# Three-term split matmuls accumulated in one 256-column PSUM group, with simpler evictions in every `mm3` projection

A Trainium2 kernel in Tile, reviewed for correctness before it was run.

## The reference

~~~python
import jax, jax.numpy as jnp
from jax import lax
import numpy as np
D_MODEL = 2048
BATCH = 1
SEQ = 256
DEPTH = 1
CHUNK = 64
HG_HEADS = 8
HG_DK = 128
HG_DV = 128
HG_WIDTH = HG_HEADS * HG_DV
AT_HEADS = 16
AT_DH = 64
AT_WIDTH = AT_HEADS * AT_DH
LEFT_CHUNKS = 8
BAND = (LEFT_CHUNKS + 1) * CHUNK
REL_CLIP = 256
N_REL = 2 * REL_CLIP + 1
D_FF = 4 * D_MODEL
N_BRANCH = 2
EPS = 1e-6
D_IN = 4 * HG_WIDTH + 3 * AT_WIDTH + N_BRANCH * D_MODEL
SPLIT_POINTS = (HG_WIDTH, 2 * HG_WIDTH, 3 * HG_WIDTH, 4 * HG_WIDTH,
                4 * HG_WIDTH + AT_WIDTH, 4 * HG_WIDTH + 2 * AT_WIDTH, 4 * HG_WIDTH + 3 * AT_WIDTH)
def rms_norm(x, w):
    xf = x.astype(jnp.float32)
    y = xf * lax.rsqrt(jnp.mean(xf * xf, axis=-1, keepdims=True) + EPS)
    return (y * w.astype(jnp.float32)).astype(x.dtype)
def hgrn2_scan(q, k, v, log_g):
    B, H, T, DK = q.shape
    DV = v.shape[-1]
    nc = T // CHUNK
    def to_chunks(a):
        return a.reshape(B, H, nc, CHUNK, a.shape[-1]).transpose(2, 0, 1, 3, 4)
    causal = jnp.tril(jnp.ones((CHUNK, CHUNK), dtype=bool))
    def step(S, inp):
        qc, kc, vc, gc = inp
        b = jnp.cumsum(gc, axis=2)
        o_inter = jnp.einsum('bhtk,bhkv->bhtv', qc * jnp.exp(b), S)
        diff = b[:, :, :, None, :] - b[:, :, None, :, :]
        decay = jnp.exp(jnp.where(causal[:, :, None], diff, -jnp.inf))
        scores = jnp.einsum('bhtk,bhtsk,bhsk->bhts', qc, decay, kc)
        o_intra = jnp.einsum('bhts,bhsv->bhtv', scores, vc)
        b_last = b[:, :, -1:, :]
        S_new = jnp.exp(b_last[:, :, 0, :])[..., None] * S + jnp.einsum(
            'bhsk,bhsv->bhkv', kc * jnp.exp(b_last - b), vc)
        return S_new, o_inter + o_intra
    S0 = jnp.zeros((B, H, DK, DV), jnp.float32)
    _, o = lax.scan(step, S0, (to_chunks(q), to_chunks(k), to_chunks(v), to_chunks(log_g)))
    return o.transpose(1, 2, 0, 3, 4).reshape(B, H, T, DV)
def chunk_band_attention(q, k, v, rel_bias):
    B, H, T, Dh = q.shape
    nc = T // CHUNK
    pad = LEFT_CHUNKS * CHUNK
    kp = jnp.pad(k, ((0, 0), (0, 0), (pad, 0), (0, 0)))
    vp = jnp.pad(v, ((0, 0), (0, 0), (pad, 0), (0, 0)))
    idx = (jnp.arange(nc) * CHUNK)[:, None] + jnp.arange(BAND)[None, :]
    kb = kp[:, :, idx, :]
    vb = vp[:, :, idx, :]
    qc = q.reshape(B, H, nc, CHUNK, Dh)
    valid = idx >= pad
    t = jnp.arange(CHUNK)
    j = jnp.arange(BAND)
    rel = t[:, None] + pad - j[None, :]
    rel_idx = jnp.clip(rel, -REL_CLIP, REL_CLIP) + REL_CLIP
    bias = rel_bias[:, rel_idx].astype(jnp.float32)
    s = jnp.einsum('bhnqd,bhnkd->bhnqk', qc, kb).astype(jnp.float32) * (Dh ** -0.5) + bias[:, None]
    s = jnp.where(valid[:, None, :], s, -jnp.inf)
    p = jax.nn.softmax(s, axis=-1).astype(v.dtype)
    o = jnp.einsum('bhnqk,bhnkd->bhnqd', p, vb)
    return o.reshape(B, H, T, Dh)
def mixer_block(u, w_in, lb, hg_norm_w, rel_bias, w_branch_a, w_branch_b, w_out):
    B, T, _ = u.shape
    z = u @ w_in
    hq, hf, hi, hg, aq, ak, av, gates = jnp.split(z, SPLIT_POINTS, axis=-1)
    def to_heads(a, h):
        return a.reshape(B, T, h, -1).transpose(0, 2, 1, 3)
    f = jax.nn.sigmoid(hf.astype(jnp.float32))
    g = lb + (1.0 - lb) * f
    log_g = jnp.log(g)
    kk = 1.0 - g
    q = jax.nn.silu(hq.astype(jnp.float32)) * (HG_DK ** -0.5)
    o = hgrn2_scan(to_heads(q, HG_HEADS), to_heads(kk, HG_HEADS),
                   to_heads(hi.astype(jnp.float32), HG_HEADS), to_heads(log_g, HG_HEADS))
    o = o.transpose(0, 2, 1, 3)
    o = rms_norm(o, hg_norm_w) * jax.nn.silu(hg.reshape(B, T, HG_HEADS, HG_DV).astype(jnp.float32))
    y_a = o.reshape(B, T, HG_WIDTH).astype(u.dtype)
    ya = chunk_band_attention(to_heads(aq, AT_HEADS), to_heads(ak, AT_HEADS),
                              to_heads(av, AT_HEADS), rel_bias)
    y_b = ya.transpose(0, 2, 1, 3).reshape(B, T, AT_WIDTH)
    gate_a, gate_b = jnp.split(jax.nn.sigmoid(gates), 2, axis=-1)
    merged = gate_a * (y_a @ w_branch_a) + gate_b * (y_b @ w_branch_b)
    return merged @ w_out
def first_inputs(seed: int = 0) -> dict:
    key = jax.random.key(seed)
    ks = jax.random.split(key, 13)
    f32 = jnp.float32
    x = jax.random.normal(ks[0], (BATCH, SEQ, D_MODEL), f32)
    w_in = jax.random.normal(ks[1], (DEPTH, D_MODEL, D_IN), f32) * D_MODEL ** -0.5
    lb_logits = jax.random.normal(ks[2], (DEPTH + 1, HG_WIDTH), f32)
    hg_norm_w = 1.0 + 0.02 * jax.random.normal(ks[3], (DEPTH, HG_DV), f32)
    rel_bias = 0.1 * jax.random.normal(ks[4], (DEPTH, AT_HEADS, N_REL), f32)
    w_branch_a = jax.random.normal(ks[5], (DEPTH, HG_WIDTH, D_MODEL), f32) * HG_WIDTH ** -0.5
    w_branch_b = jax.random.normal(ks[6], (DEPTH, AT_WIDTH, D_MODEL), f32) * AT_WIDTH ** -0.5
    w_out = jax.random.normal(ks[7], (DEPTH, D_MODEL, D_MODEL), f32) * D_MODEL ** -0.5
    norm_mix_w = 1.0 + 0.02 * jax.random.normal(ks[8], (DEPTH, D_MODEL), f32)
    norm_mlp_w = 1.0 + 0.02 * jax.random.normal(ks[9], (DEPTH, D_MODEL), f32)
    w_up = jax.random.normal(ks[10], (DEPTH, D_MODEL, D_FF), f32) * D_MODEL ** -0.5
    w_down = jax.random.normal(ks[11], (DEPTH, D_FF, D_MODEL), f32) * D_FF ** -0.5
    norm_final_w = 1.0 + 0.02 * jax.random.normal(ks[12], (D_MODEL,), f32)
    return {"x": x, "w_in": w_in, "lb_logits": lb_logits, "hg_norm_w": hg_norm_w,
            "rel_bias": rel_bias, "w_branch_a": w_branch_a, "w_branch_b": w_branch_b,
            "w_out": w_out, "norm_mix_w": norm_mix_w, "norm_mlp_w": norm_mlp_w,
            "w_up": w_up, "w_down": w_down, "norm_final_w": norm_final_w}
def first_block(x, w_in, lb_logits, hg_norm_w, rel_bias, w_branch_a, w_branch_b, w_out,
              norm_mix_w, norm_mlp_w, w_up, w_down, norm_final_w):
    lb_all = jnp.cumsum(jax.nn.softmax(lb_logits.astype(jnp.float32), axis=0), axis=0)
    h = x
    for l in range(DEPTH):
        h = h + mixer_block(rms_norm(h, norm_mix_w[l]), w_in[l], lb_all[l], hg_norm_w[l],
                            rel_bias[l], w_branch_a[l], w_branch_b[l], w_out[l])
        u = rms_norm(h, norm_mlp_w[l])
        h = h + jnp.square(jax.nn.relu(u @ w_up[l])) @ w_down[l]
    return rms_norm(h, norm_final_w)
GRID_W = 64
GM_GROUPS = 8
GM_HEAD = 128
GM_WIDTH = GM_GROUPS * GM_HEAD
CHUNK_2 = 128
NA_HEADS = 16
NA_HEAD_DIM = 64
NA_WIDTH = NA_HEADS * NA_HEAD_DIM
NA_KR = 8
NA_KC = 16
IN_COLS = 2 * GM_WIDTH + 3 * NA_WIDTH + N_BRANCH * D_MODEL
D_FF_2 = 5504
CONV_W = 3
RMS_EPS = 1e-6
LN_EPS = 1e-5
NEG_INF = -1e30
def rms_norm_2(x, g):
    xf = x.astype(jnp.float32)
    y = xf * lax.rsqrt(jnp.mean(xf * xf, axis=-1, keepdims=True) + RMS_EPS)
    return (y * g.astype(jnp.float32)).astype(x.dtype)
def gmlp_branch(uv, ln_g, ln_b, w_s, b_s):
    b, t, _ = uv.shape
    uv = jax.nn.gelu(uv)
    u, v = jnp.split(uv, 2, axis=-1)
    vf = v.astype(jnp.float32)
    mu = jnp.mean(vf, axis=-1, keepdims=True)
    var = jnp.mean(jnp.square(vf - mu), axis=-1, keepdims=True)
    v = ((vf - mu) * lax.rsqrt(var + LN_EPS) * ln_g.astype(jnp.float32)
         + ln_b.astype(jnp.float32)).astype(u.dtype)
    v = v.reshape(b, t // CHUNK_2, CHUNK_2, GM_GROUPS, GM_HEAD)
    mixed = jnp.einsum('gpq,bnqgc->bnpgc', w_s, v) + b_s.T[None, None, :, :, None]
    return u * mixed.reshape(b, t, GM_WIDTH)
def neighbourhood_attn(q, k, v, rpb):
    b, t, _ = q.shape
    rows = t // GRID_W
    kr = min(NA_KR, rows)
    def to_grid(z):
        return z.reshape(b, rows, GRID_W, NA_HEADS, NA_HEAD_DIM).transpose(0, 3, 1, 2, 4)
    qg, kg, vg = to_grid(q), to_grid(k), to_grid(v)
    r = jnp.arange(rows)
    row_start = jnp.clip(r - kr // 2, 0, rows - kr)
    row_idx = row_start[:, None] + jnp.arange(kr)[None, :]
    k_blk = kg[:, :, row_idx]
    v_blk = vg[:, :, row_idx]
    c = jnp.arange(GRID_W)
    col_start = jnp.clip(c - NA_KC // 2, 0, GRID_W - NA_KC)
    in_win = (c[None, :] >= col_start[:, None]) & (c[None, :] < col_start[:, None] + NA_KC)
    dr_i = (row_idx - r[:, None]) + (NA_KR - 1)
    dc_i = jnp.clip(c[None, :] - c[:, None], -(NA_KC - 1), NA_KC - 1) + (NA_KC - 1)
    bias = rpb.astype(jnp.float32)[:, dr_i[:, None, :, None], dc_i[None, :, None, :]]
    bias = jnp.where(in_win[None, None, :, None, :], bias, NEG_INF)
    scale = NA_HEAD_DIM ** -0.5
    s = jnp.einsum('bhrcd,bhrikd->bhrcik', qg.astype(jnp.float32),
                   k_blk.astype(jnp.float32)) * scale + bias[None]
    p = jax.nn.softmax(s.reshape(b, NA_HEADS, rows, GRID_W, kr * GRID_W), axis=-1)
    p = p.reshape(b, NA_HEADS, rows, GRID_W, kr, GRID_W)
    o = jnp.einsum('bhrcik,bhrikd->bhrcd', p, v_blk.astype(jnp.float32))
    return o.transpose(0, 2, 3, 1, 4).reshape(b, t, NA_WIDTH).astype(q.dtype)
def mixer_block_2(x, g_norm, w_in, ln_g, ln_b, w_s, b_s, rpb, w_branch, w_out):
    h = rms_norm_2(x, g_norm)
    proj = h @ w_in
    uv, qkv, gates = jnp.split(proj, [2 * GM_WIDTH, 2 * GM_WIDTH + 3 * NA_WIDTH], axis=-1)
    q, k, v = jnp.split(qkv, 3, axis=-1)
    y_a = gmlp_branch(uv, ln_g, ln_b, w_s, b_s)
    y_b = neighbourhood_attn(q, k, v, rpb)
    g_a, g_b = jnp.split(jax.nn.sigmoid(gates), 2, axis=-1)
    merged = g_a * (y_a @ w_branch[:GM_WIDTH]) + g_b * (y_b @ w_branch[GM_WIDTH:])
    return x + merged @ w_out
def conv_ffn(x, g_norm, w_up, conv_k, conv_b, w_down):
    h = rms_norm_2(x, g_norm)
    up = h @ w_up
    t = up.shape[1]
    pad = jnp.pad(up, ((0, 0), (1, 1), (0, 0)))
    up = (pad[:, :t] * conv_k[0] + pad[:, 1:t + 1] * conv_k[1]
          + pad[:, 2:t + 2] * conv_k[2] + conv_b)
    gate, val = jnp.split(up, 2, axis=-1)
    return x + (jax.nn.silu(gate) * val) @ w_down
def second_inputs(seed: int = 0) -> dict:
    key = jax.random.key(seed)
    ks = jax.random.split(key, 17)
    f32 = jnp.float32
    n = lambda k, s: jax.random.normal(k, s, f32)
    return {
        "x": n(ks[0], (BATCH, SEQ, D_MODEL)),
        "norm_mix": 1.0 + 0.1 * n(ks[1], (DEPTH, D_MODEL)),
        "w_in": n(ks[2], (DEPTH, D_MODEL, IN_COLS)) * D_MODEL ** -0.5,
        "gm_ln_g": 1.0 + 0.1 * n(ks[3], (DEPTH, GM_WIDTH)),
        "gm_ln_b": 0.01 * n(ks[4], (DEPTH, GM_WIDTH)),
        "gm_w_s": n(ks[5], (DEPTH, GM_GROUPS, CHUNK_2, CHUNK_2)) * CHUNK_2 ** -0.5,
        "gm_b_s": 1.0 + 0.1 * n(ks[6], (DEPTH, GM_GROUPS, CHUNK_2)),
        "na_rpb": 0.5 * n(ks[7], (DEPTH, NA_HEADS, 2 * NA_KR - 1, 2 * NA_KC - 1)),
        "w_branch": n(ks[8], (DEPTH, GM_WIDTH + NA_WIDTH, D_MODEL)) * GM_WIDTH ** -0.5,
        "w_out": n(ks[9], (DEPTH, D_MODEL, D_MODEL)) * D_MODEL ** -0.5,
        "norm_ffn": 1.0 + 0.1 * n(ks[10], (DEPTH, D_MODEL)),
        "w_up": n(ks[11], (DEPTH, D_MODEL, 2 * D_FF_2)) * D_MODEL ** -0.5,
        "conv_k": n(ks[12], (DEPTH, CONV_W, 2 * D_FF_2)) * CONV_W ** -0.5,
        "conv_b": 0.01 * n(ks[13], (DEPTH, 2 * D_FF_2)),
        "w_down": n(ks[14], (DEPTH, D_FF_2, D_MODEL)) * D_FF_2 ** -0.5,
        "norm_final": 1.0 + 0.1 * n(ks[15], (D_MODEL,)),
    }
def second_block(x, norm_mix, w_in, gm_ln_g, gm_ln_b, gm_w_s, gm_b_s, na_rpb, w_branch, w_out,
              norm_ffn, w_up, conv_k, conv_b, w_down, norm_final):
    for l in range(DEPTH):
        x = mixer_block_2(x, norm_mix[l], w_in[l], gm_ln_g[l], gm_ln_b[l], gm_w_s[l], gm_b_s[l],
                        na_rpb[l], w_branch[l], w_out[l])
        x = conv_ffn(x, norm_ffn[l], w_up[l], conv_k[l], conv_b[l], w_down[l])
    return rms_norm_2(x, norm_final)
def setup_inputs(seed=0):
    out = dict(first_inputs(seed))
    for name, value in second_inputs(seed + 1).items():
        if name != "x":
            out[name + "_2"] = value
    return out
def reference(
    x, w_in, lb_logits, hg_norm_w, rel_bias, w_branch_a, w_branch_b, w_out, norm_mix_w,
    norm_mlp_w, w_up, w_down, norm_final_w, norm_mix_2, w_in_2, gm_ln_g_2, gm_ln_b_2, gm_w_s_2,
    gm_b_s_2, na_rpb_2, w_branch_2, w_out_2, norm_ffn_2, w_up_2, conv_k_2, conv_b_2, w_down_2,
    norm_final_2,
):
    x = first_block(
        x, w_in, lb_logits, hg_norm_w, rel_bias, w_branch_a, w_branch_b, w_out, norm_mix_w,
        norm_mlp_w, w_up, w_down, norm_final_w,
    )
    return second_block(
        x, norm_mix_2, w_in_2, gm_ln_g_2, gm_ln_b_2, gm_w_s_2, gm_b_s_2, na_rpb_2, w_branch_2,
        w_out_2, norm_ffn_2, w_up_2, conv_k_2, conv_b_2, w_down_2, norm_final_2,
    )
_drawn_inputs = setup_inputs
def setup_inputs(seed=0):
    import zlib
    import numpy as np
    out = dict(_drawn_inputs(seed))
    spreads = {}
    factors = {'hg_norm_w': 6.794,
     'rel_bias': 5.947,
     'norm_mix_w': 4.459,
     'gm_ln_b_2': 8.0,
     'conv_b_2': 8.0,
     'norm_mlp_w': 8.0}
    for name, (base, spread) in spreads.items():
        noise = np.random.default_rng([zlib.crc32(name.encode()), seed]).standard_normal(out[name].shape)
        drawn = base * np.exp(spread * noise) if base else spread * noise
        out[name] = __import__('jax').numpy.asarray(drawn.astype(out[name].dtype))
    for name, factor in factors.items():
        out[name] = (out[name] * factor).astype(out[name].dtype)
    return out
~~~

## The kernel before

This version passed the check below.

Parts that the change does not touch are left out, as marked.

~~~python
import numpy as np
from contextlib import ExitStack
import concourse.bass as bass
import concourse.tile as tile
from concourse import mybir
F32 = mybir.dt.float32
F32R = mybir.dt.float32r
U8 = mybir.dt.uint8
AF = mybir.ActivationFunctionType
ALU = mybir.AluOpType
PSUM = bass.MemoryType.PSUM
P = 128
T = 256
D = 2048
KT = D // P
NFF1 = 8192 // P
NFF2 = 5504 // P
EPS = 1e-6
LN_EPS = 1e-5
NEG = -1e30
GATES_AHEAD = 8
HALF = 1024
CHUNK = 8
FF2_CHUNKS = [7, 7, 7, 7, 7, 8]
CV = {}
# ... lines 26 to 31 left out
CV_W = _at
# ... lines 33 to 35 left out
class Builder:
    AHEAD = 3
    DMA_AHEAD = 6
    def __init__(self, ctx, tc, io):
        self.tc, self.nc, self.io = tc, tc.nc, io
        pool = lambda name, bufs, **k: ctx.enter_context(tc.tile_pool(name=name, bufs=bufs, **k))
# ... lines 42 to 61 left out
    def big(self, s, dt=F32, shape=(P, 8, T)):
        return self.big_p.tile(list(shape), dt, tag="big", name=self.name(s))
    def h4(self, s, shape):
        return self.h4_p.tile(list(shape), F32, tag="h4", name=self.name(s))
    def mid(self, s, shape=(P, 512)):
        return self.mid_p.tile(list(shape), F32, tag="mid", name=self.name(s))
    def t256(self, s):
        return self.t_p.tile([P, T], F32, tag="t", name=self.name(s))
    def col(self, s, n=2):
        return self.s_p.tile([P, n], F32, tag="s", name=self.name(s))
    def sm(self, s):
        return self.sm_p.tile([P, 512], F32, tag="sm", name=self.name(s))
# ... lines 74 to 76 left out
    def parts(self, name, n):
        return [self.big_p.tile([P, 4, 2, T], F32R, tag="big", name=self.name(name)) for _ in range(n // 4)]
    def split(self, hi, lo, src, scale=None):
        nc = self.nc
        if scale is None:
            nc.scalar.activation(hi, src, AF.Copy)
            nc.vector.tensor_tensor(lo, src, hi.bitcast(F32), ALU.subtract)
        else:
            nc.scalar.activation(hi, src, AF.Copy, scale=scale)
            nc.vector.scalar_tensor_tensor(out=lo, in0=src, scalar=scale, in1=hi.bitcast(F32),
                                           op0=ALU.mult, op1=ALU.subtract)
    def split_x(self, tiles, m, src, scale=None, n=1):
        t, j = tiles[m // 4], m % 4
        if n == 1:
            self.split(t[:, j, 0, :], t[:, j, 1, :], src, scale)
        else:
            self.split(t[:, j : j + n, 0, :], t[:, j : j + n, 1, :], src, scale)
    def add(self, x):
        self.prog.append(x)
    def mm3(self, out, wh, wl, x, start, stop):
        nc = self.nc
        both = x.rearrange("p a t -> p (a t)")
        if stop:
            nc.tensor.matmul(out[:, :T], lhsT=wl, rhs=x[:, 0, :], start=False, stop=False)
            nc.tensor.matmul(out, lhsT=wh, rhs=both, start=start, stop=True)
        else:
            nc.tensor.matmul(out, lhsT=wh, rhs=both, start=start, stop=False)
            nc.tensor.matmul(out[:, :T], lhsT=wl, rhs=x[:, 0, :], start=False, stop=False)
    def unit_b(self, arr, u, x, evict, delay=1):
        box = {}
        def emit(i):
            def go(wh, wl):
                if i == 0:
                    box["ps"] = self.mm_p.tile([P, 512], F32, tag="mm", name=self.name("mm"))
                ps = box["ps"]
                for j in range(8):
                    kt = 8 * i + j
                    w = slice(j * P, (j + 1) * P)
                    self.mm3(ps, wh[:, w], wl[:, w], x(kt), kt == 0, kt == 15)
                if i == 1:
                    self.later(delay, lambda: evict(ps))
            return go
        return [Half(arr[2 * u + i], HALF, emit(i)) for i in range(2)]
    def units(self, units, wave=0):
        for i in range(2):
            for u in units[:wave]:
                self.add(u[i])
        for u in units[wave:]:
            self.add(u[0])
            self.add(u[1])
    def unit_a(self, arr, u, x, evict, delay=1):
        box = {}
        def emit(i):
            def go(wh, wl):
                nc = self.nc
                if i == 0:
                    box["ps"] = [self.mm_p.tile([P, 512], F32, tag="mm", name=self.name("mma")) for _ in range(2)]
                for j in range(2):
# ... lines 135 to 137 left out
                    for tt in range(2):
                        ps = box["ps"][tt]
                        ts = slice(tt * P, (tt + 1) * P)
                        nc.tensor.matmul(ps, lhsT=xt[:, 0, ts], rhs=wh[:, w], start=kt == 0, stop=False)
                        nc.tensor.matmul(ps, lhsT=xt[:, 1, ts], rhs=wh[:, w], start=False, stop=False)
                        nc.tensor.matmul(ps, lhsT=xt[:, 0, ts], rhs=wl[:, w], start=False, stop=kt == 15)
                if i == 7:
                    self.later(delay, lambda: evict(box["ps"]))
# ... lines 146 to 148 left out
    def unit_branch(self, arr, m, xa, xb, evict, before):
        def emit(i, x):
            def go(wh, wl):
                before(i)
                ps = self.mm_p.tile([P, 512], F32, tag="mm", name=self.name("mmb"))
                for kt in range(8):
                    w = slice(kt * P, (kt + 1) * P)
                    self.mm3(ps, wh[:, w], wl[:, w], x(kt), kt == 0, kt == 7)
                self.later(1, lambda: evict(i, ps))
            return go
        self.add(Half(arr[2 * m], HALF, emit(0, xa)))
        self.add(Half(arr[2 * m + 1], HALF, emit(1, xb)))
    def half_down(self, src, n_k, outs, x, evict):
        def go(wh, wl):
            for oi, m in enumerate(outs):
                ps = self.mm_p.tile([P, 512], F32, tag="mm", name=self.name("mmd"))
                for kt in range(n_k):
                    at = (oi * n_k + kt) * P
                    w = slice(at, at + P)
                    self.mm3(ps, wh[:, w], wl[:, w], x(kt), kt == 0, kt == n_k - 1)
                self.later(1, lambda ps=ps, m=m: evict(m, ps))
        self.add(Half(src, n_k * len(outs) * P, go))
    def joined(self, ps, r=None):
        nc = self.nc
        t, z = self.t256("t"), self.t256("z")
        nc.scalar.activation(t, ps[:, T:], AF.Copy)
        nc.vector.tensor_tensor(z, ps[:, :T], t, ALU.add)
        if r is not None:
            nc.vector.tensor_tensor(z, z, r, ALU.mult)
        return z
    def add_to(self, h, ps):
        self.nc.vector.tensor_tensor(h, ps[:, :T], h, ALU.add)
        self.nc.vector.tensor_tensor(h, ps[:, T:], h, ALU.add)
    def later(self, ticks, fn):
        self.due.append((self.tick + ticks, fn))
    def start_bg(self, gen, period=1.0, phases=1):
        self.bgs.append([gen, period, -1.0, phases, False])
    def step_bg(self):
        for b in list(self.bgs):
            if b[2] >= 0 and b[2] // b[1] != (b[2] - 1) // b[1]:
                if next(b[0], self) is self:
                    self.bgs.remove(b)
                b[4] = b[3] == 2
            b[2] += 1
    def step_bg_second(self):
        for b in list(self.bgs):
            if b[4]:
                b[4] = False
                if next(b[0], self) is self:
                    self.bgs.remove(b)
    def drain_bg(self):
        while self.bgs:
            self.flush(self.tick + 1)
            for b in list(self.bgs):
                if next(b[0], self) is self:
                    self.bgs.remove(b)
    def flush(self, tick):
        self.active = [g for g in self.active if next(g, self) is not self]
        now = [fn for at, fn in self.due if at <= tick]
        self.due = [d for d in self.due if d[0] > tick]
        for fn in now:
            g = fn()
            if g is not None and next(g, self) is not self:
                self.active.append(g)
    def run(self):
# ... lines 214 to 216 left out
        def dma(i, part=None):
            if i < len(halves):
                h = halves[i]
                if not part:
                    raws[i] = self.raw_p.tile([P, HALF], F32, tag="raw", name=self.name("raw"))
                s = slice(0, h.n) if part is None else slice(512 * part, 512 * part + 512)
                nc.sync.dma_start(raws[i][:, s], h.src[:, s])
        def prep(i, part=None):
            if i < len(halves):
                if not part:
                    wh = self.w_p.tile([P, HALF], F32R, tag="wh", name=self.name("wh"))
                    wl = self.w_p.tile([P, HALF], F32R, tag="wl", name=self.name("wl"))
                    parts[i] = (wh, wl)
                wh, wl = parts[i]
                s = slice(0, halves[i].n) if part is None else slice(512 * part, 512 * part + 512)
                self.split(wh[:, s], wl[:, s], raws[i][:, s])
                if part != 0:
                    raws.pop(i)
        self.begin(dma, prep)
        k = 0
        for x in self.prog:
            if not isinstance(x, Half):
                x()
                continue
# ... lines 241 to 250 left out
        while self.due or self.active:
            self.flush(k + 1000)
    def square(self, src, scale=None):
        sq = self.t256("sq")
        self.nc.scalar.activation(sq, src, AF.Square, **({} if scale is None else {"scale": scale}))
        return sq
    def add_square(self, key, sq, first, engine=None):
        acc = self.st[key]
        if first:
            (engine or self.nc.gpsimd).tensor_copy(acc, sq)
        else:
            (engine or self.nc.gpsimd).tensor_tensor(acc, acc, sq, ALU.add)
    def new_acc(self, key):
        self.st[key] = self.r_p.tile([P, T], F32, tag="acc", name=self.name("acc"), bufs=2)
    def row(self, s):
        return self.r_p.tile([P, T], F32, tag="r", name=self.name(s))
    def over_features(self, acc):
        ps = self.sm("rs")
        self.nc.tensor.matmul(ps[:, :T], lhsT=self.ones, rhs=acc, start=True, stop=True)
        return ps
    def rsqrt_eps(self, out, src, scale, preload=True):
        if preload:
            self.nc.scalar.preload_act_table_set("natural_log_exp_and_others")
        self.nc.scalar.activation(out, src, AF.Ln, scale=scale, bias=self.eps)
        self.nc.scalar.activation(out, out, AF.Exp, scale=-0.5)
    def newton(self, y, x):
        nc = self.nc
        t = self.t256("nw")
        nc.vector.tensor_tensor(t, y, y, ALU.mult)
        nc.vector.scalar_tensor_tensor(out=t, in0=t, scalar=-0.5, in1=x, op0=ALU.mult, op1=ALU.mult)
        nc.vector.scalar_tensor_tensor(out=y, in0=t, scalar=1.5, in1=y, op0=ALU.add, op1=ALU.mult)
    def make_r(self, acc, preload=True):
        ps = self.over_features(acc)
        yield
        r, x = self.row("rstd"), self.t256("ms")
        self.rsqrt_eps(r, ps[:, :T], 1.0 / D, preload)
        self.nc.vector.tensor_scalar(x, ps[:, :T], 1.0 / D, EPS, ALU.mult, ALU.add)
        self.newton(r, x)
        self.st["R"] = r
    def rows_to_cols(self, r):
        nc = self.nc
        ps = self.sm("rc")
        for tt in range(2):
            nc.tensor.matmul(ps[:, tt : tt + 1], lhsT=r[0:1, tt * P : (tt + 1) * P], rhs=self.ones[0:1, 0:1],
                             start=True, stop=True)
        yield
        c = self.r_p.tile([P, 2], F32, tag="rc", name=self.name("rcol"), bufs=2)
        nc.vector.tensor_copy(c, ps[:, 0:2])
        self.st["rc"] = c
    def begin(self, dma, prep):
        nc, io, st = self.nc, self.io, self.st
        const = lambda name, shape, dt=F32: self.const.tile(shape, dt, name=name)
# ... lines 303 to 341 left out
        def square(q):
            nc.scalar.activation(quarter(sq, q), quarter(x, q), AF.Square)
            if q:
                nc.gpsimd.tensor_tensor(a[0], a[0], a[q], ALU.add)
# ... lines 346 to 354 left out
            square(2)
            yield
            square(3)
            yield
            for w in (512, 256):
                nc.gpsimd.tensor_tensor(a[0][:, :w], a[0][:, :w], a[0][:, w : 2 * w], ALU.add)
            st["acc"] = a[0][:, :T]
            nc.gpsimd.tensor_copy(self.masks, m)
            nc.gpsimd.memset(self.scan, 1.0)
            nc.gpsimd.memset(self.scan[:, 0:1], 0.0)
            nc.gpsimd.memset(self.scan[:, P : P + 1], 0.0)
        self.active.append(squares())
    def x_of(self, key):
        st = self.st
        return lambda kt: st[key][kt // 4][:, kt % 4]
    def ev(self, key, h, scale=None):
        nc, st = self.nc, self.st
        def go(ps):
            if h == 0:
                st[key] = self.big(key)
            out = st[key][:, h, :]
            t = self.t256("t")
            nc.scalar.activation(t, ps[:, T:], AF.Copy)
            nc.vector.tensor_tensor(t, ps[:, :T], t, ALU.add)
            if scale is None:
                nc.vector.tensor_tensor(out, t, st["R"], ALU.mult)
            else:
                nc.vector.scalar_tensor_tensor(out=out, in0=t, scalar=scale, in1=st["R"], op0=ALU.mult, op1=ALU.mult)
        return go
    def ev_a(self, key, n):
        nc, st = self.nc, self.st
        def go(ps):
            if n == 0:
                st[key] = self.big(key, shape=(P, 2, 1024))
            for tt in range(2):
                nc.vector.tensor_scalar(st[key][:, tt, n * 512 : (n + 1) * 512], ps[tt], st["rc"][:, tt : tt + 1], None, ALU.mult)
        return go
    def set(self, key):
        self.add(lambda: self.st.__setitem__(key, True))
    def first(self):
        nc, io, st = self.nc, self.io, self.st
        w = io["w_in"]
        x = self.x_of("x")
        def chain():
            yield from self.make_r(st.pop("acc"))
            yield
            yield from self.rows_to_cols(st["R"])
        b = lambda key, name, h, scale=None, delay=1: self.unit_b(w[key], h, x, self.ev(name, h, scale), delay)
        self.add(lambda: self.later(5, chain))
        self.units([b("hf", "zf", h, delay=2 if h == 0 else 1) for h in range(8)], wave=4)
        self.add(lambda: self.start_bg(self.hg_gate()))
        self.units([b("hq", "zq", h) for h in range(8)])
# ... lines 407 to 415 left out
        self.add(lambda: self.start_bg(self.attention(P), 1.4, 2))
        self.merge(w["ga"], w["gb"], io["w_br"], x)
        self.out_proj(io["w_out"], io["xT"], "norm_mlp_w")
        self.ffn1()
    def hg_gate(self):
# ... lines 421 to 424 left out
        lb = self.const.tile([P, 8], F32, name="lb")
        omlb = self.const.tile([P, 8], F32, name="omlb")
        nc.vector.tensor_tensor(mx, l0, l1, ALU.max)
        nc.vector.tensor_tensor(e0, l0, mx, ALU.subtract)
        nc.vector.tensor_tensor(e1, l1, mx, ALU.subtract)
# ... lines 430 to 454 left out
    def hg_scores(self):
# ... lines 456 to 472 left out
        def prepare(B, g):
# ... lines 474 to 480 left out
            if B == P:
                nc.scalar.activation(ev_[:, :, 1, :], bv[:, :, 1, :], AF.Exp)
                nc.scalar.activation(ev_[:, :, 0, :], ev_[:, :, 0, :], AF.Exp)
            else:
                nc.gpsimd.tensor_tensor(ev_[:, :, 1, :], bv[:, :, 1, :], ref, ALU.subtract)
                nc.scalar.activation(e, e, AF.Exp)
            return e, ev_, view(kk[:, hs, :]), view(q[:, hs, :])
        def scale(pre):
            e, ev_, kv, qv = pre
            nc.vector.tensor_tensor(ev_[:, :, 0, :], ev_[:, :, 0, :], kv[:, :, 0, :], ALU.mult)
            nc.vector.tensor_tensor(ev_[:, :, 1, :], ev_[:, :, 1, :], qv[:, :, 1, :], ALU.mult)
        def products(B, g, e):
            if B == P:
                ps = self.sm("sc")
                for hh in range(4):
                    nc.tensor.matmul(ps[:, hh * P : (hh + 1) * P], lhsT=e[:, hh, 0:P], rhs=e[:, hh, P:T], start=True, stop=True)
                return [ps]
            out = []
            for tt in range(2):
                ps = self.sm("sc")
                ts = slice(tt * P, (tt + 1) * P)
                for hh in range(4):
                    if B == 0:
                        lhs, rhs = kk[:, 4 * g + hh, ts], q[:, 4 * g + hh, ts]
                    else:
                        lhs = rhs = e[:, hh, ts]
                    nc.tensor.matmul(ps[:, hh * P : (hh + 1) * P], lhsT=lhs, rhs=rhs, start=True, stop=True)
                out.append(ps)
            return out
        def place(B, g, pss):
# ... lines 511 to 515 left out
            for tt in range(2):
                dst = (sc0[:, hs, 0:P], sc1[:, hs, :])[tt]
                if B >= 32:
                    for o in range(0, P, 2 * B):
                        nc.scalar.activation(dst[o : o + B, :, o + B : o + 2 * B], v[tt][o : o + B, :, o + B : o + 2 * B], AF.Copy)
                else:
                    li = {16: 0, 8: 1, 4: 2, 2: 3, 1: 4, 0: 5}[B]
                    mask = self.masks[:, li : li + 1, :].to_broadcast([P, 4, P])
# ... lines 524 to 526 left out
        for i in range(len(jobs) + 3):
            if 0 <= i - 2 < len(jobs):
                B, g = jobs[i - 2]
                pss[i - 2] = products(B, g, pre[i - 2][0] if B else None)
            if 0 <= i - 1 < len(jobs) and jobs[i - 1][0]:
                scale(pre[i - 1])
            if 0 <= i - 2 < len(jobs):
                B, g = jobs[i - 2]
# ... lines 535 to 538 left out
            yield
        for key in ("kk", "b", "q"):
            st.pop(key)
        while "hg_in" not in st:
            yield
        yield
# ... lines 545 to 549 left out
        for h in range(9):
            if h < 8:
                ps = self.sm("o")
                nc.tensor.matmul(ps[:, :T], lhsT=hv[:, 0, h * P : (h + 1) * P], rhs=sc0[:, h, :], start=True, stop=False)
                nc.tensor.matmul(ps[:, P:T], lhsT=hv[:, 1, h * P : (h + 1) * P], rhs=sc1[:, h, :], start=False, stop=True)
            if h > 0:
                ps2 = self.sm("ss")
                nc.tensor.matmul(ps2[:, :T], lhsT=self.ones, rhs=sqs.pop(h - 1), start=True, stop=True)
            if h < 8:
                sq = sqs[h] = self.t256("osq")
                nc.scalar.activation(sq, ps[:, :T], AF.Square)
                nc.vector.tensor_copy(o[:, h, :], ps[:, :T])
            if h > 0:
                r = self.t256("or")
                self.rsqrt_eps(r, ps2[:, :T], 1.0 / P, h == 1)
                nc.vector.scalar_tensor_tensor(out=o[:, h - 1, :], in0=o[:, h - 1, :], scalar=self.cv("hg_norm_w"), in1=r,
# ... lines 566 to 576 left out
    def attention(self, n0):
        nc, st = self.nc, self.st
        aq, ak, av, bias = st.pop("aq"), st.pop("ak"), st.pop("av"), self.io["bias1" if n0 == P else "bias2"]
        yb = st["yb"] = self.parts("yb", 8)
        W = n0 + T
        sl = (slice(0, n0), slice(n0, W))
        n1 = W - T
        blocks = ((0, 0), (1, 0), (1, 1)) if n0 == P else ((0, 0), (1, 0), (0, 1), (1, 1))
        biases, scores, probs, pts, out = {}, {}, {}, {}, {}
        def load(h):
# ... lines 587 to 594 left out
        for i in range(16 + 4):
            if i < 16:
                off, j = 64 * (i % 2), i // 2
                ps = self.sm("s")
                for tt in range(2):
                    nc.tensor.matmul(ps[:, sl[tt]], lhsT=aq[off : off + 64, j, tt * P : (tt + 1) * P], rhs=ak[off : off + 64, j, 0 : n(tt)],
                                     start=True, stop=True)
            if 0 <= i - 2 < 16:
                p = probs.pop(i - 2)
                pst = self.sm("pt")
                for c, (tt, sb) in enumerate(blocks):
                    at = sl[tt].start + sb * P
                    nc.tensor.transpose(pst[:, c * P : (c + 1) * P], p[:, at : at + P], self.ident)
            two = [h for h in (i - 4, i - 3) if 0 <= h < 16] if i % 2 == 0 else []
            if two:
                po = self.sm("po")
                for kb, c in ((0, slice(0, T)), (1, slice(T - n1, T))):
                    for h in two:
                        off = 64 * (h % 2)
                        nc.tensor.matmul(po[off : off + 64, c], lhsT=av[:, kb, h * 64 : (h + 1) * 64],
                                         rhs=pts[h][:, (0, T)[kb] : (T, W)[kb]], start=kb == 0, stop=kb == 1)
            yield
            load(i + 2)
            if 0 <= i - 2 < 16:
                pt = pts[i - 2] = self.mid("pts")
                nc.scalar.activation(pt[:, :W], pst[:, :W], AF.Copy)
            if 0 <= i - 1 < 16:
                s, nm = scores.pop(i - 1)
                den = self.col("den")
                for tt in range(2):
                    nc.scalar.activation(s[:, sl[tt]], s[:, sl[tt]], AF.Exp, scale=-1.0, bias=nm[:, tt : tt + 1], accum_out=den[:, tt : tt + 1])
            if i < 16:
                b = biases.pop(i)
                t, nm2 = self.mid("sc"), self.col("nm")
                for tt in range(2):
                    nc.vector.tensor_tensor_reduce(out=t[:, sl[tt]], in0=ps[:, sl[tt]], in1=b[:, sl[tt]], op0=ALU.add, op1=ALU.min,
                                                   scale=-1.0, scalar=3.0e38, accum_out=nm2[:, tt : tt + 1])
                scores[i] = (t, nm2)
            if two:
                pts.pop(i - 4), pts.pop(i - 3)
                self.split_x(yb, (i - 4) // 2, po[:, :T])
            if 0 <= i - 1 < 16:
                nc.vector.reciprocal(den, den)
                for tt in range(2):
                    nc.vector.tensor_scalar(s[:, sl[tt]], s[:, sl[tt]], den[:, tt : tt + 1], None, ALU.mult)
                probs[i - 1] = s
            yield
    def merge(self, wga, wgb, w_br, x):
        nc, st = self.nc, self.st
        g = {}
        self.units([self.unit_b(wga, m, x, self.ev("ga", m)) for m in range(GATES_AHEAD)])
        self.units([self.unit_b(wgb, m, x, self.ev("gb", m)) for m in range(GATES_AHEAD)])
        def begin():
            self.drain_bg()
            st["m"] = self.parts("m", KT)
        def ev_gate(key, m):
            def go(ps):
                z = g[key, m] = self.joined(ps, st["R"])
                yield
                nc.scalar.activation(z, z, AF.Sigmoid)
            return go
        def sigmoid(m):
            def go(i):
                z = g["ga" if i == 0 else "gb", m] = st["ga" if i == 0 else "gb"][:, m, :]
                nc.scalar.activation(z, z, AF.Sigmoid)
            return go
        def ev_branch(m):
            def go(i, ps):
                g["v", m, i] = self.joined(ps, g.pop(("ga" if i == 0 else "gb", m)))
                if i == 1:
                    v0, v1 = g.pop(("v", m, 0)), g.pop(("v", m, 1))
                    nc.vector.tensor_tensor(v0, v0, v1, ALU.add)
                    yield
                    self.split_x(st["m"], m, v0)
            return go
        for m in range(KT):
            if m >= GATES_AHEAD:
                self.units([self.unit_b(wg, m, x, ev_gate(key, m)) for key, wg in (("ga", wga), ("gb", wgb))])
            if m == 0:
                self.add(begin)
            self.unit_branch(w_br, m, self.x_of("ya"), self.x_of("yb"), ev_branch(m), sigmoid(m) if m < GATES_AHEAD else lambda i: None)
    def out_proj(self, w_out, resid, gname):
        nc, st = self.nc, self.st
        def begin():
            for k in ("ga", "gb", "R", "x", "u"):
                st.pop(k, None)
            h = st["h"] = [self.big("h") for _ in range(2)]
            for q in range(4):
                nc.sync.dma_start(h[q // 2][:, 4 * (q % 2) : 4 * (q % 2) + 4, :], resid[:, 4 * q : 4 * q + 4, :])
            st["u"] = self.parts("u", KT)
            self.new_acc("acc")
        def ev_out(m):
            def go(ps):
                hm = st["h"][m // 8][:, m % 8, :]
                self.add_to(hm, ps)
                yield
                self.split_x(st["u"], m, hm, self.cv(gname, m))
                sq = self.square(hm)
                yield
                self.add_square("acc", sq, m == 0)
            return go
        self.add(begin)
        self.units([self.unit_b(w_out, m, self.x_of("m"), ev_out(m)) for m in range(KT)], wave=3)
    def new_r(self):
        yield from self.make_r(self.st.pop("acc"))
    def ffn1(self):
        nc, st, io = self.nc, self.st, self.io
        n_c = NFF1 // CHUNK
        acts = {}
        def ev_up(c, i):
            def go(ps):
                if i == 0:
                    acts[c] = self.parts("a", CHUNK)
                z = self.joined(ps, st["R"])
                a = self.t256("a")
                nc.vector.scalar_tensor_tensor(out=a, in0=z, scalar=0.0, in1=z, op0=ALU.max, op1=ALU.mult)
                yield
                self.split_x(acts[c], i, a)
            return go
        def up(c):
            self.units([self.unit_b(io["w_up"], c * CHUNK + i, self.x_of("u"), ev_up(c, i)) for i in range(CHUNK)],
                       wave=0 if c else 3)
        def ev_down(c):
            def go(m, ps):
                hm = st["h"][m // 8][:, m % 8, :]
                self.add_to(hm, ps)
                if c < n_c - 1:
                    return
                if m == 0:
                    st["u"] = self.parts("u", KT)
                    self.new_acc("acc")
                    self.new_acc("acc2")
                yield
                self.split_x(st["u"], m, hm, self.g12[:, m : m + 1])
                sq = self.square(hm)
                sq2 = self.square(hm, self.cv("norm_final_w", m))
                yield
# ... lines 732 to 738 left out
        def begin():
            st.pop("m")
            self.later(4, self.new_r)
            self.g12 = self.const.tile([P, KT], F32, name="g12")
# ... lines 743 to 746 left out
        for c in range(n_c):
            if c + 1 < n_c:
                up(c + 1)
            else:
                self.add(lambda: st.pop("u"))
            down(c)
    def second(self):
# ... lines 754 to 787 left out
        x = self.x_of("x")
        b = lambda key, name, h, scale=None: self.unit_b(w[key], h, x, self.ev(name, h, scale))
        self.add(begin)
        for n in range(2):
            self.unit_a(w["v"], n, x, self.ev_v(n), delay=3 if n == 0 else 1)
        self.units([b("u", "gu", i) for i in range(8)])
        self.add(lambda: self.start_bg(self.gmlp(), 2))
# ... lines 795 to 798 left out
        self.add(lambda: self.start_bg(self.attention(T), 1.4, 2))
        self.merge(w["ga"], w["gb"], io["w_br_2"], x)
        self.out_proj(io["w_out_2"], self.x1, "norm_ffn_2")
        self.ffn2()
    def ev_v(self, n):
        nc, st = self.nc, self.st
        def go(ps):
            if n == 0:
                st["gv"] = self.big("gv", shape=(P, 2, 1024))
            for tt in range(2):
                nc.scalar.activation(st["gv"][:, tt, n * 512 : (n + 1) * 512], ps[tt], AF.Gelu_apprx_tanh, scale=st["rc"][:, tt : tt + 1])
        return go
    def gmlp(self):
        nc, st, io = self.nc, self.st, self.io
        gb = self.big("lngb", shape=(P, 2, 1024))
        ws = self.big("ws", shape=(P, 2, 8, P))
        nc.sync.dma_start(gb[:, 0, :], io["ln_g"].partition_broadcast(P))
        nc.sync.dma_start(gb[:, 1, :], io["ln_b"].partition_broadcast(P))
        nc.sync.dma_start(ws[:, 0], io["w_s"])
        nc.sync.dma_start(ws[:, 1].rearrange("p g q -> p (g q)"), io["b_s"].partition_broadcast(P))
        v = st.pop("gv")
        stats = self.s_p.tile([P, 2, 2, 6], F32, tag="bn", name="bn", bufs=1)
        mv = self.s_p.tile([P, 2, 2], F32, tag="mv", name="mv", bufs=1)
# ... lines 822 to 831 left out
        for tt in range(2):
            nc.vector.tensor_scalar(v[:, tt, :], v[:, tt, :], mv[:, tt, 0:1], rs[:, tt : tt + 1], ALU.subtract, ALU.mult)
            nc.vector.tensor_tensor(v[:, tt, :], v[:, tt, :], gb[:, 0, :], ALU.mult)
            yield
            nc.vector.tensor_tensor(v[:, tt, :], v[:, tt, :], gb[:, 1, :], ALU.add)
            yield
        u = st.pop("gu")
        nc.scalar.activation(u, u, AF.Gelu_apprx_tanh)
        ya = st["ya"] = self.parts("ya", 8)
        for i in range(5):
            if i < 4:
                ps = self.sm("gm")
                for j in range(2):
                    g = 2 * i + j
                    for tt in range(2):
                        c = j * T + tt * P
                        nc.tensor.matmul(ps[:, c : c + P], lhsT=v[:, tt, g * P : (g + 1) * P], rhs=ws[:, 0, g, :], start=True, stop=True)
                t = self.mid("gmx")
                for j in range(2):
                    g = 2 * i + j
                    c = slice(j * T, (j + 1) * T)
                    bs = ws[:, 1, g : g + 1, :].to_broadcast([P, 2, P])
                    nc.vector.tensor_tensor(t[:, c].rearrange("p (n q) -> p n q", n=2), ps[:, c].rearrange("p (n q) -> p n q", n=2), bs, ALU.add)
                s = slice(2 * i, 2 * i + 2)
                tv = t.rearrange("p (g t) -> p g t", g=2)
                nc.vector.tensor_tensor(tv, tv, u[:, s, :], ALU.mult)
                self.split_x(ya, 2 * i, tv, n=2)
            yield
    def ffn2(self):
        nc, st, io = self.nc, self.st, self.io
        sizes = FF2_CHUNKS
        starts = [sum(sizes[:c]) for c in range(len(sizes))]
        n_c = len(sizes)
        acts, gates = {}, {}
        def ev_up(c, i, part):
            f = starts[c] + i
            col = part * NFF2 + f
            def go(ps):
                if i == 0 and part == 0:
                    acts[c] = self.parts("a", CHUNK)
                z = self.joined(ps, st["R"])
                yield
                y = self.t256("y")
                nc.scalar.activation(y, z, AF.Identity, scale=self.cv("conv_k_2", 86 + col), bias=self.cv("conv_b_2", col))
                nc.vector.scalar_tensor_tensor(out=y[:, 1:T], in0=z[:, 0 : T - 1], scalar=self.cv("conv_k_2", col), in1=y[:, 1:T],
                                               op0=ALU.mult, op1=ALU.add)
                nc.vector.scalar_tensor_tensor(out=y[:, 0 : T - 1], in0=z[:, 1:T], scalar=self.cv("conv_k_2", 172 + col), in1=y[:, 0 : T - 1],
                                               op0=ALU.mult, op1=ALU.add)
                yield
                if part == 0:
                    nc.scalar.activation(y, y, AF.Silu)
                    gates[f] = y
                else:
                    nc.vector.tensor_tensor(y, y, gates.pop(f), ALU.mult)
                    yield
                    self.split_x(acts[c], i, y)
            return go
        def up(c):
            us = []
            for i in range(sizes[c]):
                for part in range(2):
                    us.append(self.unit_b(io["w_up_2"], 2 * (starts[c] + i) + part, self.x_of("u"), ev_up(c, i, part)))
            self.units(us, wave=0 if c else 3)
        def ev_down(c):
            def go(m, ps):
# ... lines 897 to 909 left out
        def down(c):
            n_k = sizes[c]
            x = lambda kt: acts[c][kt // 4][:, kt % 4]
            for m in range(KT):
                src = io["w_down_2"][c * KT + m] if n_k < CHUNK else io["w_down_2_last"][m]
                self.half_down(src, n_k, [m], x, ev_down(c))
            self.add(lambda: acts.pop(c - 1, None))
# ... lines 917 to 925 left out
    def last(self):
        nc, st, io = self.nc, self.st, self.io
        for _ in self.make_r(st.pop("acc"), False):
            pass
        r = st["R"]
        for i, (e, a, n) in enumerate(((0, 0, 1), (1, 11, 2), (0, 1, 3), (0, 4, 4), (1, 13, 3), (0, 8, 3))):
            for c in sorted({(m // 8) for m in range(a, a + n)}):
                lo, hi = max(a, 8 * c), min(a + n, 8 * c + 8)
                hm = st["h"][c][:, lo - 8 * c : hi - 8 * c, :]
                (nc.vector, nc.gpsimd)[e].tensor_tensor(hm, hm, r.unsqueeze(1).to_broadcast([P, hi - lo, T]), ALU.mult)
# ... lines 936 to 958 left out
def _layout(i):
# ... lines 960 to 965 left out
    a["w_in.aq"], a["w_in.ak"], a["w_in.av"] = _b16(c(4)), _b16(c(5)), _a16(c(6))
    a["w_in.ga"], a["w_in.gb"] = _b16(w[:, 7168:9216]), _b16(w[:, 9216:11264])
    a["w_br"] = _branch(f("w_branch_a")[0], f("w_branch_b")[0])
    a["w_out"] = _b16(f("w_out")[0])
# ... lines 970 to 973 left out
    a["w_in_2.q"], a["w_in_2.k"], a["w_in_2.av"] = _b16(c(2)), _b16(c(3)), _a16(c(4))
    a["w_in_2.ga"], a["w_in_2.gb"] = _b16(w[:, 5120:7168]), _b16(w[:, 7168:9216])
    wb = f("w_branch_2")[0]
    a["w_br_2"] = _branch(wb[:1024], wb[1024:])
# ... lines 978 to 1019 left out
def kernel(**inputs):
# ... lines 1021 to 1025 left out
    for k in _LAYOUT_KEYS:
        a = arrays[f"in_{k.replace('.', '_')}"]
        ap = nc.dram_tensor(f"in_{k.replace('.', '_')}", a.shape, mybir.dt.from_np(a.dtype), kind="ExternalInput").ap()
# ... lines 1029 to 1033 left out
    io["outT"] = nc.dram_tensor("outT", (P, KT, T), F32, kind="ExternalOutput").ap()
# ... lines 1035 to 1039 left out
_LAYOUT_KEYS = [
# ... lines 1041 to 1045 left out
~~~

## The change

Each projection multiplies weights and activations that are split into a high and a low float32r part. The change accumulates all three kept products (low×high, high×low, high×high) into the same 256 PSUM columns, instead of keeping high×low in a second half that the eviction must add. Evictions then need no ScalarE copy and no joining add, so one VectorE instruction reads PSUM and applies the row scale. In the first feed-forward the squared ReLU becomes max-and-scale on VectorE followed by a ScalarE Square.

~~~diff
--- before.py
+++ after.py
@@ -94,15 +94,12 @@
     def add(self, x):
         self.prog.append(x)
     def mm3(self, out, wh, wl, x, start, stop):
         nc = self.nc
-        both = x.rearrange("p a t -> p (a t)")
-        if stop:
-            nc.tensor.matmul(out[:, :T], lhsT=wl, rhs=x[:, 0, :], start=False, stop=False)
-            nc.tensor.matmul(out, lhsT=wh, rhs=both, start=start, stop=True)
-        else:
-            nc.tensor.matmul(out, lhsT=wh, rhs=both, start=start, stop=False)
-            nc.tensor.matmul(out[:, :T], lhsT=wl, rhs=x[:, 0, :], start=False, stop=False)
+        o = out[:, :T]
+        nc.tensor.matmul(o, lhsT=wl, rhs=x[:, 0, :], start=start, stop=False)
+        nc.tensor.matmul(o, lhsT=wh, rhs=x[:, 1, :], start=False, stop=False)
+        nc.tensor.matmul(o, lhsT=wh, rhs=x[:, 0, :], start=False, stop=stop)
     def unit_b(self, arr, u, x, evict, delay=1):
         box = {}
         def emit(i):
             def go(wh, wl):
@@ -167,19 +164,14 @@
                     w = slice(at, at + P)
                     self.mm3(ps, wh[:, w], wl[:, w], x(kt), kt == 0, kt == n_k - 1)
                 self.later(1, lambda ps=ps, m=m: evict(m, ps))
         self.add(Half(src, n_k * len(outs) * P, go))
-    def joined(self, ps, r=None):
-        nc = self.nc
-        t, z = self.t256("t"), self.t256("z")
-        nc.scalar.activation(t, ps[:, T:], AF.Copy)
-        nc.vector.tensor_tensor(z, ps[:, :T], t, ALU.add)
-        if r is not None:
-            nc.vector.tensor_tensor(z, z, r, ALU.mult)
+    def scaled(self, ps, r):
+        z = self.t256("z")
+        self.nc.vector.tensor_tensor(z, ps[:, :T], r, ALU.mult)
         return z
     def add_to(self, h, ps):
         self.nc.vector.tensor_tensor(h, ps[:, :T], h, ALU.add)
-        self.nc.vector.tensor_tensor(h, ps[:, T:], h, ALU.add)
     def later(self, ticks, fn):
         self.due.append((self.tick + ticks, fn))
     def start_bg(self, gen, period=1.0, phases=1):
         self.bgs.append([gen, period, -1.0, phases, False])
@@ -372,15 +364,12 @@
         def go(ps):
             if h == 0:
                 st[key] = self.big(key)
             out = st[key][:, h, :]
-            t = self.t256("t")
-            nc.scalar.activation(t, ps[:, T:], AF.Copy)
-            nc.vector.tensor_tensor(t, ps[:, :T], t, ALU.add)
             if scale is None:
-                nc.vector.tensor_tensor(out, t, st["R"], ALU.mult)
+                nc.vector.tensor_tensor(out, ps[:, :T], st["R"], ALU.mult)
             else:
-                nc.vector.scalar_tensor_tensor(out=out, in0=t, scalar=scale, in1=st["R"], op0=ALU.mult, op1=ALU.mult)
+                nc.vector.scalar_tensor_tensor(out=out, in0=ps[:, :T], scalar=scale, in1=st["R"], op0=ALU.mult, op1=ALU.mult)
         return go
     def ev_a(self, key, n):
         nc, st = self.nc, self.st
         def go(ps):
@@ -648,9 +637,9 @@
             self.drain_bg()
             st["m"] = self.parts("m", KT)
         def ev_gate(key, m):
             def go(ps):
-                z = g[key, m] = self.joined(ps, st["R"])
+                z = g[key, m] = self.scaled(ps, st["R"])
                 yield
                 nc.scalar.activation(z, z, AF.Sigmoid)
             return go
         def sigmoid(m):
@@ -659,9 +648,9 @@
                 nc.scalar.activation(z, z, AF.Sigmoid)
             return go
         def ev_branch(m):
             def go(i, ps):
-                g["v", m, i] = self.joined(ps, g.pop(("ga" if i == 0 else "gb", m)))
+                g["v", m, i] = self.scaled(ps, g.pop(("ga" if i == 0 else "gb", m)))
                 if i == 1:
                     v0, v1 = g.pop(("v", m, 0)), g.pop(("v", m, 1))
                     nc.vector.tensor_tensor(v0, v0, v1, ALU.add)
                     yield
@@ -704,11 +693,11 @@
         def ev_up(c, i):
             def go(ps):
                 if i == 0:
                     acts[c] = self.parts("a", CHUNK)
-                z = self.joined(ps, st["R"])
                 a = self.t256("a")
-                nc.vector.scalar_tensor_tensor(out=a, in0=z, scalar=0.0, in1=z, op0=ALU.max, op1=ALU.mult)
+                nc.vector.scalar_tensor_tensor(out=a, in0=ps[:, :T], scalar=0.0, in1=st["R"], op0=ALU.max, op1=ALU.mult)
+                nc.scalar.activation(a, a, AF.Square)
                 yield
                 self.split_x(acts[c], i, a)
             return go
         def up(c):
@@ -868,9 +857,9 @@
             col = part * NFF2 + f
             def go(ps):
                 if i == 0 and part == 0:
                     acts[c] = self.parts("a", CHUNK)
-                z = self.joined(ps, st["R"])
+                z = self.scaled(ps, st["R"])
                 yield
                 y = self.t256("y")
                 nc.scalar.activation(y, z, AF.Identity, scale=self.cv("conv_k_2", 86 + col), bias=self.cv("conv_b_2", col))
                 nc.vector.scalar_tensor_tensor(out=y[:, 1:T], in0=z[:, 0 : T - 1], scalar=self.cv("conv_k_2", col), in1=y[:, 1:T],
~~~

## The check

The check is the build for the chip, then a run in the instruction-level simulator with its race detector on. The run must end, and the outputs must be finite and agree with the reference within bounds. The ways it can end:

A. it passes
B. a data race: two accesses to the same memory (SBUF, PSUM or DRAM) that nothing orders, a PSUM bank conflict among them
C. a semaphore race: a wait that different increments can meet, or an increment or clear that is not ordered with a wait and can change what the wait sees
D. deadlock or hang: instructions wait on each other for ever, whether the build finds the cycle, the simulator stops, or the run times out
E. NaN or inf turns up in an output or on the way
F. wrong values: finite, but they differ from the reference by more than the check allows
G. a read of memory that was never written or still holds another tile's data, or an access out of bounds
H. the build refuses the kernel: no space, an operand or instruction that the hardware rules do not allow, or a check of the builder such as low-precision accumulation
I. the chip stops the program with an error

## The review, before the run

**Accumulation group.** `mm3` now issues `wl·hi` with `start=start`, `wh·lo` with both flags False, and `wh·hi` with `stop=stop`, all into `o = out[:, :T]`.
- Callers pass `kt == 0` as start and 15, 7 or `n_k - 1` as the stop index, so a group has one start and one stop. That is 48, 24 or `3*n_k` matmuls.
- The start clears the written bits of the whole bank (the Trainium skill, "PSUM — Partial Sum Buffer"). Each `mm` tile is `[P, 512]` float32, one full bank, so no other open group shares it.
- The first matmul covers all 256 columns, so every later one adds onto written data.
- The product set is unchanged: the old sum of halves was also `wh·hi + wl·hi + wh·lo`. `unit_a` already uses this single accumulator.

**Columns T: onward are now never written.** A remaining reader would see NaN or stale data.
- `ev`, the former `joined` sites and `add_to` now read only `ps[:, :T]`.
- `add_to` drops its second add, which is right because the low term is already inside.
- `ev_a` and `ev_v` read full width, but from `unit_a`, which still fills 512 columns.
- The `sm` tiles are a separate tag with their own writers.
- The left-out `ev_down` body of `ffn2` should go through `add_to`; it cannot be seen here.

**Removed name.** `joined` is gone. All four visible callers (`ev_gate`, `ev_branch`, both `ev_up`) were converted, and each already passed `r`, so dropping the `r=None` default loses nothing visible.

**PSUM slot lifetime.** Formerly `ps` was released by an add that did not need `R`; now its release waits for `R`. This could close a cycle if the `over_features` matmul sat behind a matmul waiting for that slot.
- An eviction looks up `st["R"]` when emitted, before and after the change. `make_r` sets it only after emitting the ones-matmul, Ln/Exp and Newton steps, so `R`'s whole chain precedes every eviction that uses it.
- The last emitted access of each `ps` stays in the same eviction call, so the live count of `mm` at each allocation is unchanged.
- In `ffn1`, `later(4, self.new_r)` against `wave=3` leaves three tiles open around that point, as before.

**Tag "t".** Each eviction now allocates fewer tiles: `ev` none, `scaled` one instead of two, `ffn1` one instead of three. The order of the rest is unchanged, so pressure only falls. `z` still lives across the yield in `ffn2` and in `g`, as before.

**Operand rules.** Each new VectorE instruction has one PSUM input; the other is `R`, a gate tile or `h` in SBUF. Outputs are SBUF float32. `x[:, 1, :]` is a contiguous `[P, 256]` slice written by `split`, the same shape as the `x[:, 0, :]` operand already used with `wl`.

**Squared ReLU.** `max(ps, 0) * R` equals `relu(ps*R)` because `R` is a positive reciprocal root. The in-place Square gives `relu(z)²`, matching `max(z,0)*z`. Square is already used by `self.square`, its generation budget is one ULP (the Trainium skill, "ScalarE: Activation LUTs"), and the build places any table load. Tile orders the VectorE write, the Square and `split_x` by the tile `a`.

**Other numerics.** One float32 accumulator takes 48 terms instead of two taking 32 and 16. The difference is at rounding level. Scaling PSUM directly by `R` saves a rounding.

**Races.** Tile derives every semaphore from the accesses. Removing the ScalarE reader leaves fewer engine pairs on the tiles that it read.

**Least trusted place:** the eviction code outside the listing, should any of it still read the upper half or call `joined`; next, the longer hold of `mm` banks until `R`.

Chances: A 93%, B 0.5%, C 0.5%, D 1.5%, E 0.5%, F 1.5%, G 1%, H 1.3%, I 0.2%.

Forecast: A

## The result

The version passed the check. It also gave the right result on a Trainium2 chip.

## Which parts matter

Each of these was run through the same check:

- the change without its part at lines 98 to 104 (from `both = x.rearrange("p a t -> p (a t)")`) of the kernel before: passed the check
- the change without its part at lines 181 to 382 (from `self.nc.vector.tensor_tensor(h, ps[:, T:], h, ALU.add)`) of the kernel before: read memory that it had not written, or went out of bounds ("RuntimeError: Attempt to read data for psum tensor mm_25_180 (id: 1) accessed memory that's uninitialized")

## Why

**The unwritten half of the bank.** This is the place where the change could most easily have broken. The new `mm3` writes only `o = out[:, :T]`, so columns `T:` of every `mm` tile that `unit_b`, `unit_branch` or `half_down` fills are never written. Every eviction of such a tile must therefore stop reading them.

One run decides this. With the new `mm3` kept and the part at lines 181 to 382 left out, `add_to` and `ev` still read `ps[:, T:]`. The simulator refused the read: "Attempt to read data for psum tensor mm_25_180 (id: 1) accessed memory that's uninitialized". An eviction site left at the old range is the small slip that breaks this change.

The full change passed under the same check, so no executed eviction still reads that half. This includes the parts of `ev_down` that are not printed. `ev_a` and `ev_v` still read all 512 columns, and they are safe because `unit_a` still writes them all.

**The accumulation group.** `start` is true only for `kt == 0`, and it now sits on the `wl` matmul, which comes first. That matmul covers all 256 columns. The next two have `start=False` and add. The tile is `[P, 512]` float32, 2 KiB per partition, which is a whole bank, so clearing the bank's bits touches no other group.

Leaving the start flag on the last of the three would have discarded the first two products of `kt == 0`. That slip was not run.

**The product set.** Before, `wh·hi + wl·hi` stood in the first half and `wh·lo` in the second, and the eviction added them. Now all three share one accumulator. By reading, the sum is the same apart from rounding order.

The runs do not test the low-activation term. With lines 98 to 104 left as they were, `wh·lo` still goes to columns `T:`, and the new evictions never read it. That version loses the term in every `mm3` product (`unit_a` keeps its own), and it passed. So the check does not notice whether `wh·lo` is present there. Nothing shown says whether the term is merely small against the bounds or is zero in the simulator's float32r.

**Waiting for `R`.** Before, the add in `joined` or `ev` released the PSUM tile without needing `st["R"]`; now one instruction reads both, except in `ev_branch`, where the factor is a gate tile. In code order `make_r` emits the ones-matmul, the Ln and Exp and the Newton steps, and only then runs `self.st["R"] = r`. Every eviction that looks up `st["R"]` is emitted after that. The ones-matmul writes an `sm` tile, not an `mm` tile, so `R` does not itself need one of the slots that wait for it. The build found no cycle over slots and the run ended.

**SBUF slots and operands.** `ev` allocates no `t` tile now, `scaled` allocates one where `joined` took two, and the first feed-forward takes one where it took three. Each new VectorE instruction has a single PSUM input; its other tensor is `R`, a gate or `h` in SBUF.

**Squared ReLU.** `scalar=0.0, in1=st["R"], op0=ALU.max, op1=ALU.mult` gives `max(ps, 0)·R`, and the Square gives its square. With `R` positive this equals the old `max(z, 0)·z`. Dropping the Square would leave a plain ReLU; that was not run.

## On a chip

This version also gave the right result on a Trainium2 chip, so the pass is confirmed there for the inputs used. The Trainium skill's "PSUM — Partial Sum Buffer" says that a kernel in which one group clears another's written bits gets wrong numbers on the chip without an error; here each group has its own bank and `start=start` stands on its first matmul, which can be read in the code. How the chip rounds float32r against the simulator rests on nothing shown.

## The review in hindsight

The forecast of A was right. The step that decided it was the search for readers of "Columns T: onward": the review went through `ev`, the former `joined` sites and `add_to`, and separated off the `unit_a` tiles that still fill 512 columns. The run without the eviction part failed on exactly such a read.

The place it trusted least, eviction code outside the listing, is closed by the pass of the whole change. One detail was loose: it said a remaining reader "would see NaN or stale data", whereas the simulator refused the read outright.

Its statement that the product set is unchanged holds by reading. It did not say that the check might be blind to the high×low product, and the run with the old `mm3` shows that it is.

## What to carry to other kernels

When a change narrows what a matmul writes in PSUM, list every reader of that tile and compare its column range with the written one; a single eviction left at the old range reads unwritten memory. Check also that the start flag has moved to whichever matmul is now first in the bank; here it also covers every column that later matmuls add to. A pass does not prove that a small correction term is still summed: here a version that lost one of three products passed too, so that term must be checked by reading the code.
